# A change to a kernel

A Trainium2 kernel in raw Bass. Each change is traced through the code before it is run; then its result is given, and at the end why.

## The inputs

From the reference program:

~~~python
D_MODEL = 1024
BATCH = 1
SEQ = 256
DEPTH = 1
CHUNK = 64
N_META = 16
BLOCK = math.gcd(N_META, CHUNK)
N_MIXERS = 2
N_LAYERS_A = (DEPTH + N_MIXERS - 1) // N_MIXERS
N_LAYERS_B = DEPTH // N_MIXERS
EPS = 1e-6
D_FF = 2816
A_HEADS = 8
A_DK = D_MODEL // 2 // A_HEADS
A_DV = D_MODEL // A_HEADS
A_CONV = 4
A_QK = A_HEADS * A_DK
A_V = A_HEADS * A_DV
A_COLS = 2 * A_QK + 2 * A_V + 2 * A_HEADS
B_HEADS = 8
B_DK = 128
B_DV = D_MODEL // B_HEADS
B_F = B_HEADS * B_DK
B_I = B_HEADS * B_DV
B_COLS = 2 * B_F + 2 * B_I
DEPTH_2 = 2
HEAD_DIM = 64
N_ATT_HEADS = 8
ATT_WIDTH = N_ATT_HEADS * HEAD_DIM
N_CONV_GROUPS = 8
CONV_WIDTH = 512
MIX_WIDTH = ATT_WIDTH + CONV_WIDTH
IN_COLS = 4 * ATT_WIDTH + 4 * CONV_WIDTH
CONV_K = 3
DILATED_CONFIGS = ((128, 1), (512, 4), (2048, 16))
NUM_BUCKETS = 32
MAX_DISTANCE = 1024
Q_BLOCK = 128
_drawn_inputs = setup_inputs
def setup_inputs(seed=0):
    out = dict(first_inputs(seed))
    for name, value in second_inputs(seed + 1).items():
        if name != "x":
            out[name + "_2"] = value
    return out
def setup_inputs(seed=0):
    import zlib
    import numpy as np
    out = dict(_drawn_inputs(seed))
    spreads = {}
    factors = {'a_conv_b': 3.932, 'rel_bias_2': 3.425, 'post_norm_g_2': 4.11}
    for name, (base, spread) in spreads.items():
        noise = np.random.default_rng([zlib.crc32(name.encode()), seed]).standard_normal(out[name].shape)
        drawn = base * np.exp(spread * noise) if base else spread * noise
        out[name] = __import__('jax').numpy.asarray(drawn.astype(out[name].dtype))
    for name, factor in factors.items():
        out[name] = (out[name] * factor).astype(out[name].dtype)
    return out
~~~

## The kernel

This version passes the check below. Parts that the changes do not touch are left out, as marked.

~~~python
from contextlib import ExitStack
import numpy as np
import concourse.bass as bass
from concourse import mybir
F32 = mybir.dt.float32
F32R = mybir.dt.float32r
ALU = mybir.AluOpType
ACT = mybir.ActivationFunctionType
AX_X = mybir.AxisListType.X
P = 128
D = 1024
KT = D // P
S = 256
NMETA = 16
T = S + NMETA
DFF = 2816
NF = DFF // P
NH = 8
EPS = 1e-6
# ... lines 20 to 33 left out
V_C = V_CW2 + 24
V_GB = V_C + 8
NVEC = V_GB + 2
C_ID = 0
# ... lines 38 to 58 left out
    mult = (np.abs(rel) <= 64).astype(np.float64) + (rel % 4 == 0) + (rel % 16 == 0)
# ... lines 60 to 65 left out
        self.handle, self.count, self.at = handle, 0, {}
def tick(signal, event):
    signal.count += 1
    signal.at[event] = signal.count
    return signal.handle, 1
# ... lines 71 to 76 left out
def build(nc, xT, wst, wada, vec, cst, tab, rb, outT):
    ctx = ExitStack()
    with ctx:
        def sb(name, shape, dt=F32, c=ctx):
            return c.enter_context(nc.sbuf_tensor(name, shape, dt))
        NRAW, NW, NADR = 5, 5, 3
# ... lines 83 to 85 left out
        hT = sb("hT", [P, KT, T])
        u1 = sb("u1", [P, KT, T], F32R)
        u2 = sb("u2", [P, KT, T], F32R)
# ... lines 89 to 92 left out
        hyg = sb("hyg", [P, 2, T])
        wts = sb("wts", [P, 24])
        dz = sb("dz", [P, 256], F32R)
        sums = sb("sums", [P, 12])
# ... lines 97 to 102 stand in the diff
        gh = sb("gh", [P, 24])
        cact = sb("cact", [P, KT])
        mod = sb("mod", [P, 48])
# ... lines 106 to 110 left out
        rst = sb("rst", [P, 4])
        eps3 = sb("eps3", [P, 4])
        eps0 = sb("eps0", [P, 4])
        Bt = sb("Bt", [P, NH, 384])
        rbs = sb("rbs", [NH, 32])
        ps = ctx.enter_context(nc.psum_tensor("ps", [P, 8, 512], F32))
# ... lines 117 to 119 left out
        for n in (T, S):
# ... lines 121 to 128 left out
            if ax is None:
                ax = ExitStack()
                zp = sb("zp", [P, 2, T + 3], F32, ax)
                cv = sb("cv", [P, 2, T], F32, ax)
                qkA = sb("qk", [P, 8, T], F32, ax)
                vT = sb("vT", [P, 2, T], F32, ax)
                Vs = sb("Vs", [P, 3, NH, 130], F32, ax)
                SW = sb("SW", [P, 4, 640], F32, ax)
                ytm = sb("ytm", [P, 3, 2, P], F32, ax)
                og = sb("og", [P, NH, S], F32, ax)
# ... lines 139 to 149 left out
        qk, Vt, sg, Sb, PT, st_, at_, cu, cw_, m1, m2 = ([] for _ in range(11))
# ... lines 151 to 164 left out
        ident = cs[:, C_ID:C_ID + 128]
        ones = cs[:, C_ONE:C_ONE + 128]
        mk = cs[:, C_MASK:C_MASK + 272]
        r0 = tmp[:, 2, :]
# ... lines 169 to 173 left out
        gi, fx_, t1, t2, Fc, on = (g8[:, i, :] for i in range(6))
# ... lines 175 to 177 left out
        C_F, C_A, C_L = (0, 99), 66, (165, 205)
        NTOK, OFF = {"f0": T, "a": S, "f1": S, "l0": S}, {"f0": 0, "a": 16, "f1": 16, "l0": 16}
# ... lines 180 to 184 left out
        def tok_tiles(n):
            return [(0, 128), (128, 256)] + ([(256, 272)] if n == T else [])
# ... lines 187 to 196 left out
        def norm_gain(i, k):
            return vc[:, V_NG + 8 * i + k:V_NG + 8 * i + k + 1]
        def tap_of(l, tap, j):
            return vc[:, V_CW2 + 12 * l + 4 * tap + j:V_CW2 + 12 * l + 4 * tap + j + 1]
        def a_tap(tap, j):
            return vc[:, V_CW + 8 * tap + j:V_CW + 8 * tap + j + 1]
        signals = []
        def signal(name):
            signals.append(Signal(ctx.enter_context(nc.semaphore(name))))
            return signals[-1]
        s_raw = [signal(f"raw_landed{i}") for i in range(NRAW)]
        s_adr = [signal(f"adr_landed{i}") for i in range(NADR)]
        s_x = [signal(f"x_landed{i}") for i in range(4)]
        s_vec, s_cst, s_msk, s_fold = signal("vec_landed"), signal("cst_landed"), signal("msk_landed"), signal("fold_landed")
# ... lines 211 to 223 stand in the diff
        s_zero, s_cv, s_gate, s_acol, s_swm, s_swd, s_den, s_og = signal("zp_zeroed"), signal("conv_tap"), signal("gate_step"), signal("acol_made"), signal("sw_masked"), signal("sw_weighted"), signal("den_step"), signal("og_times_y")
        s_sb, s_max, s_rec, s_cu, s_tap, s_fin = signal("sb_made"), signal("max_made"), signal("rec_made"), signal("cu_zeroed"), signal("tap_made"), signal("out_made")
        s_eps, s_one, s_xacc, s_pow, s_bias, s_accy, s_accg = signal("eps_set"), signal("ones_set"), signal("x_sq_added"), signal("pow_made"), signal("bias_row"), signal("sq_added"), signal("sqg_added")
        s_hp, s_pad, s_nrm, s_m2, s_cp = signal("h_added_pool"), signal("pads_set"), signal("p_normalised"), signal("m2_made"), signal("conv_gated")
# ... lines 228 to 230 left out
        def at(s, event):
            return s.at.get(event, 1) if counting[0] else s.at[event]
        def read(key):
            b, k = bank[key]
            return s_bank[b].handle, k
        def reading(key):
            return s_bank[bank[key][0]].handle, 1
        def bank_of(key):
            return bank[key][0]
        def tensor(e):
            rot, spare, uses = [0], [], [0] * 8
            def place(key, b=None):
                if b is None:
                    b = spare.pop() if spare else rot[0] % 4
                    rot[0] += b < 4
                if uses[b]:
                    e.wait_ge(s_bank[b].handle, uses[b])
                uses[b] += 1
                bank[key] = (b, uses[b])
                return b
# ... lines 251 to 265 left out
            def dense(count):
                for _ in range(count):
                    e.matmul(ps[:, 4, 0:256], dz[:, 0:128], dz[:, :], start=True, stop=True)
# ... lines 269 to 271 left out
            def head(keys, c, x1, x2, n, high, low, order=range(KT), fill=6, hook=None):
                e.wait_ge(s_split.handle, c + len(keys))
                b_ = [place(key) for key in keys]
                dense(fill)
                for i, kt in enumerate(order):
                    if hook:
                        hook(i)
                    o = kt * P
                    last = i == KT - 1
                    e.wait_ge(*high(kt))
                    if last:
                        e.wait_ge(*low(kt))
                        for j, b in enumerate(b_):
                            m = products(ps[:, b, 0:n], c + j, kt, x1[:, kt, :], x2[:, kt, :], False, True)
                            m.then_inc(*tick(s_proj, keys[j]))
                            last_of[c + j] = keys[j]
                        break
                    for j, b in enumerate(b_):
                        e.matmul(ps[:, b, 0:n], w1[:, (c + j) % NW, o:o + P], x1[:, kt, :], start=i == 0, stop=False)
                        e.matmul(ps[:, b, 0:n], w2[:, (c + j) % NW, o:o + P], x1[:, kt, :], start=False, stop=False)
                    e.wait_ge(*low(kt))
                    for j, b in enumerate(b_):
                        e.matmul(ps[:, b, 0:n], w1[:, (c + j) % NW, o:o + P], x2[:, kt, :], start=False, stop=False)
                if len(keys) == 4:
                    spare.append(7)
# ... lines 297 to 302 left out
            def spread(key, b, n, col):
                b = place(key, b)
                for j, (a, z) in enumerate(sum_tiles(n)):
                    m = e.transpose(ps[:, b, a:z], col[0:z - a, j:j + 1].broadcast_to([z - a, P]),
                                    cs[0:z - a, C_ID:C_ID + z - a])
                m.then_inc(*tick(s_spread, key))
            def u_of(s):
                return (lambda k: (s_u1.handle, at(s_u1, (s, k)))), (lambda k: (s_u2.handle, at(s_u2, (s, k))))
# ... lines 311 to 316 left out
            def first_stage():
                x1, x2 = u1[:, :, :], u2[:, :, :]
# ... lines 319 to 392 left out
            def mixer_out(s, c, x1, x2, high, low, order, hook=None):
                keys = [("out", s, j) for j in range(KT)]
# ... lines 395 to 413 left out
            def both_scales(s, n, rows_of_gains=False):
                if rows_of_gains:
                    gain_rows(0)
                    dense(1)
                e.wait_ge(s_pow.handle, at(s_pow, ("r1", s)))
                spread(("r1", s), 6, n, rst)
                if rows_of_gains:
                    gain_rows(1)
                    dense(3)
                else:
                    dense(6)
                e.wait_ge(s_pow.handle, at(s_pow, ("r2", s)))
                spread(("r2", s), 5, n, rst2)
            def gain_rows(half):
                b = place(("grow", half))
                e.wait_ge(s_G.handle, at(s_G, ("GP", 1)))
                for j in range(4):
                    k = 4 * half + j
                    m = e.transpose(ps[:, b, 128 * j:128 * j + 128], GP2[:, 1, k:k + 1].broadcast_to([P, P]), ident)
                m.then_inc(*tick(s_grow, half))
# ... lines 434 to 439 stand in the diff
                    for j, (a, z) in enumerate(tok_tiles(T)):
                        m = e.transpose(ps[0:z - a, b, 128 * j:128 * j + 128], vT[:, h % 2, a:z], ident)
                    m.then_inc(*tick(s_vtr, h))
                def gate_block(h):
                    block(("og", h), c + 17 + h, x1[:, :, 16:T], x2[:, :, 16:T], S)
                def weights(k):
                    e.wait_ge(s_gate.handle, at(s_gate, "nM"))
                    b = place(("mask", k), 4)
# ... lines 448 to 451 left out
                    m.then_inc(*tick(s_mask, k))
                    e.wait_ge(s_qkA.handle, at(s_qkA, 4 + k))
# ... lines 454 to 460 left out
                    m.then_inc(*tick(s_score, ("a", k)))
                def sums_over_keys(h):
                    e.wait_ge(*read(("score", h)))
                    if h == NH - 1:
                        e.wait_ge(*read(("vt", h)))
                    b = place(("num", h), None if h < NH - 2 else 5 + 2 * (h % 2))
                    for t, parts in enumerate(((0, 256), (128, 384, 512))):
                        for j, o in enumerate(parts):
                            m = e.matmul(ps[:, b, 130 * t:130 * t + 129], SW[:, h % 4, o:o + 128], Vs[:, j, h, 0:129],
                                         start=j == 0, stop=j == len(parts) - 1, skip_group_check=True)
                    m.then_inc(*tick(s_num, h))
                def output(h):
                    e.wait_ge(*read(("num", h)))
                    b = place(("y", h), 6)
                    for t in range(2):
# ... lines 476 to 485 stand in the diff
                b = place(("gt",), 6)
                for j, (a, z) in enumerate(tok_tiles(T)):
                    e.transpose(ps[0:z - a, b, 8 * j:8 * j + 8], t1[:, a:z], cs[0:8, C_ID:C_ID + 8])
# ... lines 489 to 491 left out
                m.then_inc(*tick(s_gtr, 0))
# ... lines 493 to 509 left out
            def second_stage():
                x1, x2 = u1[:, :, 0:S], u2[:, :, 0:S]
# ... lines 512 to 514 left out
                def spread_scale(i):
                    if i == KT // 2:
                        e.wait_ge(s_pow.handle, at(s_pow, ("r2", "a")))
                        spread(("r2", "a"), 5, S, rst2)
                keys = [("in", 1, i) for i in range(2 * NF)]
# ... lines 520 to 522 left out
            def attention(l):
                x1, x2 = u1[:, :, 0:S], u2[:, :, 0:S]
# ... lines 525 to 551 left out
                keys = [("qk", l, j) for j in range(8)]
# ... lines 553 to 578 left out
            def token_outputs():
# ... lines 580 to 597 left out
                early = KT - NW
# ... lines 599 to 603 left out
                        last_of[c + i] = ("tok", i, 1, 1)
                rows_of_h(0)
                for i in range(early, KT):
                    products_of(i, 1)
# ... lines 608 to 614 stand in the diff
            both_scales("f1", S)
            attention(0)
            mixer_out("l0", C_L[0] + 32, m1[0], m2[0], lambda k: (s_m1.handle, at(s_m1, (0, k))),
                      lambda k: (s_m2.handle, at(s_m2, (0, k))), ORDER)
            both_scales("l0", S, True)
            attention(1)
            token_outputs()
        def scalar(e):
            made = [0]
            def split_to(c):
                while made[0] <= min(c, NCHUNK - 1):
                    k = made[0]
                    made[0] += 1
                    e.wait_ge(s_raw[k % NRAW].handle, 16 * (k // NRAW + 1))
                    if k >= NW:
                        e.wait_ge(s_proj.handle, at(s_proj, last_of[k - NW]))
                    e.copy(w1[:, k % NW, :], raw[:, k % NRAW, :]).then_inc(*tick(s_upper, k))
            def proj(key):
                e.wait_ge(s_proj.handle, at(s_proj, key))
            def out_of(key, n=S):
                return ps[:, bank_of(key), 0:n]
# ... lines 636 to 698 left out
            def mixer_out(s, c):
                for j in range(KT):
# ... lines 701 to 710 left out
                    e.mul(y, src, gain).then_inc(*reading(key))
            def gain_rows():
                for half in range(2):
                    e.wait_ge(s_grow.handle, at(s_grow, half))
                    e.copy(grow[:, 512 * half:512 * half + 512], ps[:, bank_of(("grow", half)), :]).then_inc(
                        *reading(("grow", half)))
            def normalised(s, n, shift):
                for k in range(KT):
                    e.wait_ge(*(read(("r2", s)) if k == KT - 1 else (s_tmp.handle, at(s_tmp, (s, k)))))
                    nxt = {"f0": "a", "f1": "l0", "l0": "l1"}[s]
                    if shift is None:
                        e.copy(u1[:, k, 0:n], tmp[:, k % 4, 0:n]).then_inc(*tick(s_u1, (nxt, k)))
                    else:
                        e.activation(u1[:, k, 0:n], tmp[:, k % 4, 0:n], ACT.Identity, bias=shift(k)).then_inc(
# ... lines 725 to 747 stand in the diff
                    if j == 3:
                        e.wait_ge(s_gact.handle, at(s_gact, "abs"))
                        e.activation(t2, t1, ACT.Exp, scale=-1.0).then_inc(*tick(s_gact, "exp"))
                        e.wait_ge(s_gact.handle, at(s_gact, "exp"))
                        e.activation(t1, t2, ACT.Ln, bias=cs[0:8, C_ONE:C_ONE + 1]).then_inc(*tick(s_gact, "ln"))
                    e.wait_ge(s_cv.handle, at(s_cv, (j, 2)))
                    e.activation(qkA[:, j, :], cv[:, i, :], ACT.Silu, bias=vc[:, V_CB + j:V_CB + j + 1]).then_inc(
                        *tick(s_qkA, j))
                e.wait_ge(s_acol.handle, at(s_acol, "acol"))
                e.activation(emc[:, :, :], ps[:, 6, 32:48].rearrange("p (t h) -> p t h", h=8), ACT.Exp,
# ... lines 758 to 765 stand in the diff
                        e.wait_ge(*(read(("mask", k)) if i else (s_swm.handle, at(s_swm, h))))
                        for j, (_, o, ta, te, np_) in enumerate(COL):
                            w = SW[0:np_, h % 4, o:o + te - ta]
                            m = e.activation(w, w, ACT.Exp, bias=acol[0:np_, j, h:h + 1])
                        m.then_inc(*tick(s_sw, h))
                def sums_over_keys(h):
# ... lines 772 to 774 left out
                    b = bank_of(("num", h))
                    e.mul(ytm[:, h % 3, 0, :], ps[:, b, 0:128], den[:, h % 3, 2:3])
                    m = e.mul(ytm[:, h % 3, 1, :], ps[:, b, 130:258], den[:, h % 3, 3:4])
                    m.then_inc(*reading(("num", h)))
                def output(h):
                    e.wait_ge(*read(("y", h)))
                    e.copy(y1[:, h, :], og[:, h, :]).then_inc(*tick(s_y1, h))
# ... lines 782 to 787 stand in the diff
                    if 0 < h < NH - 2:
                        output(h - 1)
                    sums_over_keys(h)
                    if h % 2 == 0 and h < NH - 2:
                        weights(h // 2 + 1)
                for h in (5, 6, 7):
# ... lines 794 to 803 stand in the diff
                    proj(key)
                    if before:
                        e.wait_ge(*read(before))
                    e.activation(cw_[l][:, 4, :], out_of(key), ACT.Tanh, scale=0.5).then_inc(*tick(s_tanh, key))
                def split_mix(k, src):
                    e.copy(m1[l][:, k, :], src).then_inc(*tick(s_m1, (l, k)))
                split_to(c + NW - 1)
                for j in range(8):
                    if j > 3:
                        split_to(c + j + NW - 1)
                    proj(("qk", l, j))
                    b = bank_of(("qk", l, j))
                    e.copy(qk[l][:, j, :], ps[:, b, S - 1::-1] if j < 4 else ps[:, b, 0:S]).then_inc(*reading(("qk", l, j)))
# ... lines 817 to 834 left out
                for i in range(21):
# ... lines 836 to 853 left out
                    elif p_ == 0:
                        proj(key)
                        if k > 1:
                            e.wait_ge(*read(("g", l, i - 3)))
                        e.copy(cw_[l][:, 0, :], out_of(key)).then_inc(*reading(key))
            def token_outputs():
                split_to(NCHUNK - 1)
                for t in range(2):
                    for hf in range(2):
                        proj(("tok", KT - 1, t, hf))
                        e.activation(ygf[:, 1024 * t + 512 * hf:1024 * t + 512 * hf + 512], ps[:, bank_of(("tok", t, hf)), :],
                                     ACT.Square, scale=1.0 / 32,
                                     accum_out=st4[:, 2 * t + hf:2 * t + hf + 1]).then_inc(*tick(s_osq, (t, hf)))
            def shift_of(l):
                return lambda k: mod[:, 24 * l + k:24 * l + k + 1]
# ... lines 869 to 877 stand in the diff
            ffn_out(1, "f1", S)
            normalised("f1", S, shift_of(0))
            attention(0)
# ... lines 881 to 883 left out
            normalised("l0", S, shift_of(1))
            attention(1)
            token_outputs()
        def vector(e):
            made, added = [0], [0]
            def split_to(c):
                while made[0] <= min(c, NCHUNK - 1):
                    k = made[0]
                    made[0] += 1
                    e.wait_ge(s_upper.handle, k + 1)
                    e.tensor_tensor(w2[:, k % NW, :], raw[:, k % NRAW, :], w1[:, k % NW, :].bitcast(F32),
                                    ALU.subtract).then_inc(*tick(s_split, k))
            def proj(key):
                e.wait_ge(s_proj.handle, at(s_proj, key))
            def out_of(key, n=S):
                return ps[:, bank_of(key), 0:n]
# ... lines 900 to 973 left out
                e.tensor_copy(msh[:, 0:3], sst[:, 0:3]).then_inc(*tick(s_stat, ("msh", "x")))
                e.tensor_scalar(eps0[:, 0:3], sst[:, 0:3], EPS, None, ALU.mult).then_inc(*tick(s_stat, ("eps", "x")))
                split_to(6)
                e.wait_ge(s_spread.handle, at(s_spread, ("r1", "x")))
                e.tensor_copy(r0, ps[:, 6, 0:T]).then_inc(*reading(("r1", "x")))
# ... lines 979 to 1035 left out
            def first_scale(s, n, eps_of):
                tt = sum_tiles(n)
                e.wait_ge(s_colsum.handle, at(s_colsum, ("sum", s) if s[0] == "f" else ("sq", s, 7)))
                if eps_of is None:
                    m = e.tensor_scalar(sst[:, 0:2], ps[:, 7, 0:4:2], EPS, None, ALU.add)
                else:
                    m = e.tensor_tensor(sst[:, 0:2], ps[:, 7, 0:4:2], eps_of[:, 0:2], ALU.add)
                    if n == T:
                        m = e.tensor_tensor(sst[0:16, 2:3], ps[0:16, 7, 4:5], eps_of[0:16, 2:3], ALU.add)
                m.then_inc(*tick(s_stat, ("sst", s)))
                e.wait_ge(s_stat.handle, at(s_stat, ("sst", s)))
                e.reciprocal(inv[:, 0:len(tt)], sst[:, 0:len(tt)]).then_inc(*tick(s_stat, ("inv", s)))
                e.wait_ge(s_stat.handle, at(s_stat, ("inv", s)))
                for j, (a, z) in enumerate(tt):
                    m = e.tensor_scalar(msq[0:z - a, j:j + 1], ps[0:z - a, 7, 2 * j + 1:2 * j + 2], inv[0:z - a, j:j + 1],
                                        msh[0:z - a, j:j + 1], ALU.mult, ALU.add)
                m.then_inc(*reading(("sum", s)))
            def second_scale(s, n):
                tt = sum_tiles(n)
                e.wait_ge(s_pow.handle, at(s_pow, ("r1", s)))
                e.wait_ge(s_colsum.handle, at(s_colsum, ("sumc", s)))
                e.wait_ge(*read(("sum", s)))
                for j, (a, z) in enumerate(tt):
                    m = e.tensor_scalar(msq[0:z - a, j:j + 1], ps[0:z - a, 5, j:j + 1], rst[0:z - a, j:j + 1],
                                        msq[0:z - a, j:j + 1], ALU.mult, ALU.add)
                m.then_inc(*reading(("sumc", s)))
                e.wait_ge(*read(("sumc", s)))
                e.tensor_scalar(msh[:, 0:len(tt)], msq[:, 0:len(tt)], EPS, None, ALU.max).then_inc(*tick(s_stat, ("max", s)))
            def scaled(s, k, n):
                m = e.tensor_tensor(yg[:, k, 0:n], yg[:, k, 0:n], ps[:, 6, 0:n], ALU.mult)
                if k == KT - 1:
                    m.then_inc(*reading(("r1", s)))
                else:
                    m.then_inc(*tick(s_scaled, (s, k)))
            def h_added(s, k, n):
                h = hT[:, k, OFF[s]:OFF[s] + n]
                e.wait_ge(s_scaled.handle, at(s_scaled, (s, k)))
                e.tensor_tensor(h, h, yg[:, k, 0:n], ALU.add).then_inc(*tick(s_hd, (s, k)))
            def normalised(s, nxt, n, gain, shift, eps_of):
# ... lines 1075 to 1086 left out
                for k in range(KT):
# ... lines 1088 to 1094 left out
                    if k == 0:
                        e.wait_ge(s_spread.handle, at(s_spread, ("r2", s)))
                    if k in (0, 4):
                        e.wait_ge(s_hd.handle, at(s_hd, (s, k)))
                    else:
                        e.wait_ge(s_hp.handle, at(s_hp, (s, k)))
                    m = e.scalar_tensor_tensor(tmp[:, k % 4, 0:n], hT[:, k, OFF[s]:OFF[s] + n], gain(k), ps[:, 5, 0:n],
                                               ALU.mult, ALU.mult)
                    if k == KT - 1:
                        m.then_inc(*reading(("r2", s)))
                    else:
                        m.then_inc(*tick(s_tmp, (s, k)))
                    if k:
                        lower(k - 1)
# ... lines 1109 to 1121 stand in the diff
                        e.tensor_scalar(fx_, fx_, vc[0:8, V_GB + 1:V_GB + 2], None, ALU.add).then_inc(*tick(s_gate, "f"))
                    elif stage == 2:
                        e.wait_ge(s_gact.handle, at(s_gact, "ln"))
                        e.scalar_tensor_tensor(t2, fx_, 0.0, t1, ALU.min, ALU.subtract).then_inc(*tick(s_gate, "lf"))
                        e.memset(on, 1.0).then_inc(*tick(s_gate, "on"))
                        e.wait_ge(s_gate.handle, at(s_gate, "on"))
                        e.tensor_tensor_scan(Fc, on, t2, 0.0, ALU.mult, ALU.add).then_inc(*tick(s_gate, "F"))
                        e.wait_ge(s_gate.handle, at(s_gate, "F"))
                        e.tensor_tensor(t1, gi, Fc, ALU.subtract).then_inc(*tick(s_gate, "a"))
                        e.wait_ge(s_gate.handle, at(s_gate, "a"))
                        e.tensor_tensor_scan(t2, on, t1, 0.0, ALU.mult, ALU.max).then_inc(*tick(s_gate, "M"))
                    elif stage == 3:
                        e.wait_ge(s_gate.handle, at(s_gate, "M"))
                        e.tensor_scalar(rows[:, 0, :], t2[:, 16:T], -1.0, None, ALU.mult).then_inc(*tick(s_gate, "-M"))
                        e.tensor_tensor(rows[:, 1, :], Fc[:, 16:T], t2[:, 16:T], ALU.add).then_inc(*tick(s_gate, "m"))
                        e.memset(nM3[:, :].bitcast(F32), 0.0).then_inc(*tick(s_gate, "0"))
                        e.wait_ge(s_gate.handle, at(s_gate, "0"))
                        e.tensor_copy(nM3[0:8, :], rows[:, 0, :]).then_inc(*tick(s_gate, "hi"))
                        e.wait_ge(s_gate.handle, at(s_gate, "hi"))
                        e.tensor_tensor(rows[:, 2, :], rows[:, 0, :], nM3[0:8, :].bitcast(F32), ALU.subtract).then_inc(
                            *tick(s_gate, "rest"))
                        e.wait_ge(s_gate.handle, at(s_gate, "rest"))
                        e.tensor_copy(nM3[32:40, :], rows[:, 2, :])
                        e.tensor_copy(hi_[:, :], rows[:, 2, :]).then_inc(*tick(s_gate, "mid"))
                        e.wait_ge(s_gate.handle, at(s_gate, "mid"))
# ... lines 1147 to 1174 stand in the diff
                e.tensor_copy(acol[:, 0:2, :], ps[:, 6, 0:16].rearrange("p (j h) -> p j h", h=8))
                e.tensor_copy(acol[0:16, 2, :], ps[0:16, 6, 16:24]).then_inc(*tick(s_acol, "acol"))
                e.wait_ge(*read(("gt",)))
                e.tensor_scalar(emc[:, :, :], emc[:, :, :], 2.0, None, ALU.mult).then_inc(*tick(s_acol, "emc"))
                def weights(k):
                    e.wait_ge(s_mask.handle, at(s_mask, k))
                    for i in range(2):
# ... lines 1182 to 1187 left out
                        m.then_inc(*(reading(("mask", k)) if i else tick(s_swm, h)))
                def weighted(k):
                    e.wait_ge(s_score.handle, at(s_score, ("a", k)))
# ... lines 1191 to 1197 left out
                def denominators(h):
# ... lines 1199 to 1205 left out
                    if h > 2:
                        e.wait_ge(*read(("num", h - 3)))
                    e.reciprocal(den[:, h % 3, 2:4], d).then_inc(*tick(s_den, (h, 2)))
                def output(h):
                    e.wait_ge(s_ytr.handle, at(s_ytr, h))
                    e.scalar_tensor_tensor(og[:, h, :], og[:, h, :], 1.0, ps[:, 6, 0:S], ALU.add, ALU.mult).then_inc(
                        *reading(("y", h)))
                    if h:
                        lower(h - 1)
                def lower(h):
# ... lines 1216 to 1229 stand in the diff
                    if h % 2 == 0 and h < NH - 2:
                        weights(h // 2 + 1)
                        weighted(h // 2 + 1)
                for h in (5, 6, 7):
                    output(h)
# ... lines 1235 to 1261 stand in the diff
                e.memset(cu[l][:, 0:1], 0.0)
                e.memset(cu[l][:, S + 1:S + 2], 0.0).then_inc(*tick(s_cu, l))
                e.wait_ge(s_cu.handle, at(s_cu, l))
                def scores(k):
                    e.wait_ge(s_score.handle, at(s_score, (l, k)))
                    if l == 0 and k == 0:
                        e.wait_ge(s_btile.handle, 16 * NH)
                    for i in range(2):
# ... lines 1270 to 1274 left out
                        e.scalar_tensor_tensor(Sb[l][:, x, 1, :], ps[:, b, S:2 * S], 0.125, Bt[:, h, 128:384], ALU.mult,
                                               ALU.add).then_inc(*reading(("s", l, h)))
                        e.wait_ge(*read(("s", l, h)))
# ... lines 1278 to 1330 left out
            def token_outputs():
                split_to(NCHUNK - 1)
                for t in range(2):
                    gy = [ygf[:, 1024 * t + 512 * hf:1024 * t + 512 * hf + 512] for hf in range(2)]
                    def weighed_half(hf):
                        e.wait_ge(s_osq.handle, at(s_osq, (t, hf)))
                        e.tensor_tensor(gy[hf], ps[:, bank_of(("tok", t, hf)), :], grow[:, 512 * hf:512 * hf + 512],
                                        ALU.mult).then_inc(*reading(("tok", t, hf)))
                    e.wait_ge(*read(("grow", 1)))
                    weighed_half(0)
                    e.wait_ge(s_osq.handle, at(s_osq, (t, 1)))
                    e.scalar_tensor_tensor(sst[:, t:t + 1], st4[:, 2 * t:2 * t + 1], EPS, st4[:, 2 * t + 1:2 * t + 2],
                                           ALU.add, ALU.add).then_inc(*tick(s_stat, ("tok", t)))
                    weighed_half(1)
                    e.wait_ge(s_pow.handle, at(s_pow, ("tok", t)))
                    e.wait_ge(s_hrow.handle, at(s_hrow, t))
                    for hf in range(2):
                        e.wait_ge(*read(("tok", t, hf)))
                        e.scalar_tensor_tensor(gy[hf], gy[hf], rst[:, t:t + 1], ps[:, 4 + 2 * t + hf, :], ALU.mult,
                                               ALU.add).then_inc(*tick(s_fin, (t, hf)))
# ... lines 1351 to 1359 stand in the diff
            layer_gains(1)
            attention(0)
            split_to(C_L[0] + 36)
            mixer_out("l0", C_L[0] + 32)
            normalised("l0", "l1", S, lambda k: G2[:, 1, k:k + 1], lambda k: mod[:, 24 + k:25 + k], None)
            attention(1)
            token_outputs()
        def gpsimd(e):
            def first_input():
                e.memset(eps3[:, :], -0.5).then_inc(*tick(s_eps, 0))
                e.memset(msh[:, :], 1.0).then_inc(*tick(s_one, "msh"))
# ... lines 1371 to 1375 left out
                e.tensor_tensor(rst[:, :], sst[:, :], eps3[:, :], ALU.pow).then_inc(*tick(s_one, "rst"))
# ... lines 1377 to 1382 left out
                e.tensor_tensor(rst[:, 0:3], sst[:, 0:3], eps3[:, 0:3], ALU.pow).then_inc(*tick(s_pow, ("r1", "x")))
# ... lines 1384 to 1402 left out
            def first_power(s, n):
                nt = len(sum_tiles(n))
                e.wait_ge(s_stat.handle, at(s_stat, ("sst", s)))
                e.tensor_tensor(rst[:, 0:nt], sst[:, 0:nt], eps3[:, 0:nt], ALU.pow).then_inc(*tick(s_pow, ("r1", s)))
            def second_power(s, n):
                nt = len(sum_tiles(n))
                e.wait_ge(s_stat.handle, at(s_stat, ("max", s)))
                e.tensor_tensor(rst2[:, 0:nt], msh[:, 0:nt], eps3[:, 0:nt], ALU.pow).then_inc(*tick(s_pow, ("r2", s)))
            def h_added(s, n, ks):
                for k in ks:
                    h = hT[:, k, OFF[s]:OFF[s] + n]
                    e.wait_ge(*(read(("r1", s)) if k == KT - 1 else (s_scaled.handle, at(s_scaled, (s, k)))))
                    e.tensor_tensor(h, h, yg[:, k, 0:n], ALU.add).then_inc(*tick(s_hp, (s, k)))
            def boundary(s, n):
                first_power(s, n)
                second_power(s, n)
                h_added(s, n, (1, 2, 3, 5, 6, 7))
            def attention(l):
# ... lines 1421 to 1426 left out
                def split_mix(k, src):
                    e.wait_ge(s_m1.handle, at(s_m1, (l, k)))
                    e.tensor_tensor(m2[l][:, k, :], src, m1[l][:, k, :].bitcast(F32), ALU.subtract).then_inc(
                        *tick(s_m2, (l, k)))
                for i in range(21):
# ... lines 1432 to 1438 left out
                    if 4 <= i < 20 and p_ == 3:
                        e.wait_ge(*read(("g", l, i)))
                        e.tensor_tensor(cw_[l][:, 2, :], cw_[l][:, 2, :], cw_[l][:, 3, :], ALU.mult).then_inc(
                            *tick(s_cp, (l, k - 1)))
# ... lines 1443 to 1450 stand in the diff
            e.memset(SW[:, :, 512:640], 0.0).then_inc(*tick(s_pad, "SW"))
            e.wait_ge(s_pad.handle, at(s_pad, "SW"))
            e.memset(Vs[:, :, :, 128:129], 2.0).then_inc(*tick(s_pad, "last"))
            first_power("a", S)
            h_added("a", S, (2,))
            second_power("a", S)
            h_added("a", S, (3, 5, 6, 7))
            squares("f1", S)
            boundary("f1", S)
# ... lines 1460 to 1462 left out
            for t in range(2):
                e.wait_ge(s_stat.handle, at(s_stat, ("tok", t)))
                e.tensor_tensor(rst[:, t:t + 1], sst[:, t:t + 1], eps3[:, t:t + 1], ALU.pow).then_inc(*tick(s_pow, ("tok", t)))
# ... lines 1466 to 1594 left out
~~~

## The check

Each version is built for the chip and then run in the instruction-level simulator with its race detector on. The run must end, and the outputs must be finite and agree with the reference within bounds. A version can fail by a data race, a semaphore race, a deadlock, NaN or inf, wrong values, a read of memory that it has not written, or a refusal by the build. The simulator fills memory that was never written with NaN and refuses most reads of bytes that still belong to an earlier tile.

## Change 1, to the kernel above

~~~diff
--- before.py
+++ after.py
@@ -97,6 +97,7 @@
         msh = sb("msh", [P, 4])
         msq = sb("msq", [P, 4])
         rst2 = sb("rst2", [P, 4])
+        rv = sb("rv", [P, 4])
         tmp = sb("tmp", [P, 4, T])
         vc = sb("vc", [P, NVEC])
         cs = sb("cs", [P, NCONST])
@@ -211,13 +212,13 @@
         s_tab, s_rb, s_brow, s_btile = signal("tab_landed"), signal("rb_landed"), signal("bias_stored"), signal("bias_landed")
         s_out = signal("out_stored")
         s_proj, s_colsum, s_spread, s_ada = signal("proj_done"), signal("colsum_done"), signal("spread_done"), signal("ada_summed")
-        s_vtr, s_gtr, s_mask, s_score = signal("v_transposed"), signal("gates_transposed"), signal("mask_spread"), signal("scores_done")
+        s_vtr, s_rvtr, s_gtr, s_mask, s_score = signal("v_transposed"), signal("scale_transposed"), signal("gates_transposed"), signal("mask_spread"), signal("scores_done")
         s_num, s_ytr, s_ptr, s_val = signal("numerators_done"), signal("y_transposed"), signal("p_transposed"), signal("values_done")
         s_grow, s_hrow = signal("gain_rows_done"), signal("h_rows_done")
         s_bank = [signal(f"bank{b}_read") for b in range(8)]
         s_upper, s_u1, s_h1, s_si = signal("w1_made"), signal("u1_made"), signal("h1_made"), signal("silu_made")
         s_sq, s_sqg, s_tanh, s_y1, s_m1 = signal("sq_made"), signal("sqg_made"), signal("tanh_made"), signal("y1_made"), signal("m1_made")
-        s_zp, s_qkA, s_gact, s_sw, s_exp, s_osq = signal("zp_copied"), signal("qk_made"), signal("log_gate"), signal("sw_exp"), signal("exp_made"), signal("out_squared")
+        s_cvm, s_qkA, s_gact, s_sw, s_exp, s_osq = signal("cv_begun"), signal("qk_made"), signal("log_gate"), signal("sw_exp"), signal("exp_made"), signal("out_squared")
         s_split, s_u2, s_h2, s_y2 = signal("w2_made"), signal("u2_made"), signal("h2_made"), signal("y2_made")
         s_dz, s_wts, s_cact, s_gh, s_first, s_acc, s_part, s_mod = signal("dz_made"), signal("wts_made"), signal("cact_made"), signal("gh_made"), signal("x_squares"), signal("ada_added"), signal("ada_folded"), signal("mod_made")
         s_hy, s_stat, s_scaled, s_hd, s_tmp, s_G = signal("hy_made"), signal("norm_step"), signal("y_scaled"), signal("h_added_dve"), signal("tmp_made"), signal("gains_made")
@@ -434,6 +435,19 @@
             def mlstm():
                 x1, x2 = u1[:, :, :], u2[:, :, :]
                 c = C_A
+                dense(4)
+                e.wait_ge(s_pow.handle, at(s_pow, ("r1", "f0")))
+                spread(("r1", "f0"), 6, T, rst)
+                def spread_scale(i):
+                    if i == KT // 2:
+                        e.wait_ge(s_pow.handle, at(s_pow, ("r2", "f0")))
+                        spread(("r2", "f0"), 5, T, rst2)
+                def scale_columns():
+                    b = place(("rv",), 6)
+                    e.wait_ge(*read(("r2", "f0")))
+                    for j, (a, z) in enumerate(tok_tiles(T)):
+                        m = e.transpose(ps[0:z - a, b, 128 * j:128 * j + 128], r0[:, a:z], ident)
+                    m.then_inc(*tick(s_rvtr, 0))
                 def v_transpose(h):
                     e.wait_ge(*read(("v", h)))
                     b = place(("vt", h), None if h >= NH - 2 else 4 + h % 2)
@@ -476,10 +490,12 @@
                         m = e.transpose(ps[:, b, 128 * t:128 * t + 128], ytm[:, h % 3, t, :], ident)
                     m.then_inc(*tick(s_ytr, h))
                 keys = [("gates",)] + [(x, j) for j in range(8) for x in ("qk", "v")]
-                head(keys[:3], c, x1, x2, T, *u_of("a"))
+                head(keys[:3], c, x1, x2, T, *u_of("a"), hook=spread_scale)
                 for j in range(8):
                     if j:
                         block(("qk", j), c + 1 + 2 * j, x1, x2, T)
+                        if j == 1:
+                            scale_columns()
                         block(("v", j), c + 2 + 2 * j, x1, x2, T)
                         v_transpose(j - 1)
                 e.wait_ge(s_gate.handle, at(s_gate, "m"))
@@ -608,7 +624,6 @@
                 rows_of_h(1)
             first_stage()
             ffn_out(0, "f0", T)
-            both_scales("f0", T)
             mlstm()
             second_stage()
             ffn_out(1, "f1", S)
@@ -725,23 +740,30 @@
                             *tick(s_u1, (nxt, k)))
             def mlstm():
                 c = C_A
-                e.wait_ge(s_zero.handle, 1)
+                def v_scaled(h):
+                    b = bank_of(("vt", h))
+                    e.wait_ge(s_vtr.handle, at(s_vtr, h))
+                    if h == 0:
+                        e.wait_ge(s_pad.handle, at(s_pad, "last"))
+                        e.wait_ge(*read(("rv",)))
+                    for j, n in enumerate((P, P, NMETA)):
+                        m = e.mul(Vs[0:n, j, h, 0:128], ps[0:n, b, 128 * j:128 * j + 128], rv[0:n, j:j + 1])
+                    m.then_inc(*reading(("vt", h)))
                 split_to(c + NW - 1)
                 for j in range(8):
                     i = j % 2
                     if j:
                         split_to(c + 1 + 2 * j + NW - 1)
-                    proj(("qk", j))
-                    if j > 1:
-                        e.wait_ge(s_cv.handle, at(s_cv, (j - 2, 2)))
-                    e.copy(zp[:, i, 3:3 + T], out_of(("qk", j), T)).then_inc(*tick(s_zp, j))
-                    e.mul(cv[:, i, :], out_of(("qk", j), T), a_tap(3, j)).then_inc(*reading(("qk", j)))
+                    e.wait_ge(*read(("qk", j)))
+                    e.mul(cv[:, i, :], zp[:, i, 3:3 + T], a_tap(3, j)).then_inc(*tick(s_cvm, j))
                     if j:
                         split_to(c + 2 + 2 * j + NW - 1)
                     proj(("v", j))
                     if j > 1:
                         e.wait_ge(s_vtr.handle, at(s_vtr, j - 2))
                     e.copy(vT[:, i, :], out_of(("v", j), T)).then_inc(*reading(("v", j)))
+                    if j:
+                        v_scaled(j - 1)
                     if j == 2:
                         e.wait_ge(s_gate.handle, at(s_gate, "f"))
                         e.activation(t1, fx_, ACT.Abs).then_inc(*tick(s_gact, "abs"))
@@ -758,8 +780,8 @@
                              scale=-1.0).then_inc(*reading(("gt",)))
                 def gate_block(h):
                     split_to(c + 17 + h + NW - 1)
-                    proj(("og", h))
-                    e.activation(og[:, h, :], out_of(("og", h)), ACT.Tanh, scale=0.5).then_inc(*reading(("og", h)))
+                    e.wait_ge(*read(("og", h)))
+                    e.activation(og[:, h, :], og[:, h, :], ACT.Tanh, scale=0.5).then_inc(*tick(s_tanh, ("og", h)))
                 def weights(k):
                     for i in range(2):
                         h = 2 * k + i
@@ -782,6 +804,7 @@
                 gate_block(0)
                 weights(0)
                 gate_block(1)
+                v_scaled(7)
                 for h in range(NH):
                     if h < NH - 2:
                         gate_block(h + 2)
@@ -794,10 +817,10 @@
                     output(h)
                 split_to(c + 29)
                 mixer_out("a", c + 25)
-            def weighed():
+            def weighed(s, nxt, n, g):
                 for k in range(KT):
-                    e.wait_ge(*((s_hd.handle, at(s_hd, ("a", k))) if k in (0, 1, 4) else (s_hp.handle, at(s_hp, ("a", k)))))
-                    e.mul(u1[:, k, 0:S], hT[:, k, 16:16 + S], norm_gain(4, k)).then_inc(*tick(s_u1, ("f1", k)))
+                    e.wait_ge(*((s_hd.handle, at(s_hd, (s, k))) if k in (0, 1, 4) else (s_hp.handle, at(s_hp, (s, k)))))
+                    e.mul(u1[:, k, 0:n], hT[:, k, OFF[s]:OFF[s] + n], norm_gain(g, k)).then_inc(*tick(s_u1, (nxt, k)))
             def attention(l):
                 c = C_L[l]
                 def tanh_of(key, before):
@@ -869,9 +892,9 @@
             first_input()
             ffn_in(0, T)
             ffn_out(0, "f0", T)
-            normalised("f0", T, None)
+            weighed("f0", "a", T, 2)
             mlstm()
-            weighed()
+            weighed("a", "f1", S, 4)
             split_to(C_F[1] + NW - 1)
             e.wait_ge(s_spread.handle, at(s_spread, ("r1", "a")))
             ffn_in(1, S)
@@ -1109,13 +1132,14 @@
                 lower(KT - 1)
             def mlstm():
                 c = C_A
-                e.wait_ge(s_spread.handle, at(s_spread, ("r2", "f0")))
                 e.memset(zp[:, :, 0:3], 0.0).then_inc(*tick(s_zero, 0))
-                split_to(c + NW - 1)
                 proj(("gates",))
+                e.wait_ge(*read(("r2", "f0")))
                 b = bank_of(("gates",))
-                e.tensor_scalar(gi, ps[0:8, b, 0:T], vc[0:8, V_GB:V_GB + 1], None, ALU.add).then_inc(*tick(s_gate, "i"))
-                e.tensor_copy(fx_, ps[32:40, b, 0:T]).then_inc(*reading(("gates",)))
+                e.tensor_tensor(gi, ps[0:8, b, 0:T], r0[0:8, :], ALU.mult).then_inc(*tick(s_gate, "zi"))
+                e.tensor_tensor(fx_, ps[32:40, b, 0:T], r0[32:40, :], ALU.mult).then_inc(*reading(("gates",)))
+                e.wait_ge(s_gate.handle, at(s_gate, "zi"))
+                e.tensor_scalar(gi, gi, vc[0:8, V_GB:V_GB + 1], None, ALU.add).then_inc(*tick(s_gate, "i"))
                 def log_gates(stage):
                     if stage == 0:
                         e.wait_ge(*read(("gates",)))
@@ -1147,28 +1171,29 @@
                         e.tensor_tensor(nM3[64:72, :], rows[:, 2, :], hi_[:, :].bitcast(F32), ALU.subtract)
                         e.wait_ge(s_msk.handle, 16)
                         e.tensor_copy(e3[:, :], cs[0:72, C_E3:C_E3 + 8]).then_inc(*tick(s_gate, "nM"))
-                def v_copied(h):
-                    b = bank_of(("vt", h))
-                    e.wait_ge(s_vtr.handle, at(s_vtr, h))
-                    if h == 0:
-                        e.wait_ge(s_pad.handle, at(s_pad, "last"))
-                    e.tensor_copy(Vs[:, 0:2, h, 0:128], ps[:, b, 0:256].rearrange("p (j v) -> p j v", v=128))
-                    e.tensor_copy(Vs[0:16, 2, h, 0:128], ps[0:16, b, 256:384]).then_inc(*reading(("vt", h)))
                 for j in range(8):
                     i = j % 2
                     if j:
                         split_to(c + 1 + 2 * j + NW - 1)
-                    e.wait_ge(s_zp.handle, at(s_zp, j))
+                    proj(("qk", j))
+                    if j > 1:
+                        e.wait_ge(s_cv.handle, at(s_cv, (j - 2, 2)))
+                    e.tensor_tensor(zp[:, i, 3:3 + T], out_of(("qk", j), T), r0, ALU.mult).then_inc(*reading(("qk", j)))
+                    if j == 1:
+                        e.wait_ge(s_rvtr.handle, 1)
+                        e.tensor_copy(rv[:, 0:2], ps[:, 6, 0:256:128])
+                        e.tensor_copy(rv[0:16, 2:3], ps[0:16, 6, 256:257]).then_inc(*reading(("rv",)))
                     for tap in range(3):
                         if tap == 0:
-                            e.wait_ge(*read(("qk", j)))
+                            if j == 0:
+                                e.wait_ge(s_zero.handle, 1)
+                            e.wait_ge(s_cvm.handle, at(s_cvm, j))
                         else:
                             e.wait_ge(s_cv.handle, at(s_cv, (j, tap - 1)))
                         e.scalar_tensor_tensor(cv[:, i, :], zp[:, i, tap:tap + T], a_tap(tap, j), cv[:, i, :], ALU.mult,
                                                ALU.add).then_inc(*tick(s_cv, (j, tap)))
                     if j:
                         split_to(c + 2 + 2 * j + NW - 1)
-                        v_copied(j - 1)
                     if 2 <= j < 6:
                         log_gates(j - 2)
                 e.wait_ge(s_gtr.handle, 1)
@@ -1216,14 +1241,19 @@
                     e.wait_ge(s_y1.handle, at(s_y1, h))
                     e.tensor_tensor(y2[:, h, :], og[:, h, :], y1[:, h, :].bitcast(F32), ALU.subtract).then_inc(
                         *tick(s_y2, h))
+                def gate_scaled(h):
+                    proj(("og", h))
+                    e.tensor_tensor(og[:, h, :], out_of(("og", h)), r0[:, 16:T], ALU.mult).then_inc(*reading(("og", h)))
                 split_to(c + 17 + NW - 1)
+                gate_scaled(0)
                 weights(0)
                 weighted(0)
                 split_to(c + 18 + NW - 1)
-                v_copied(7)
+                gate_scaled(1)
                 for h in range(NH):
                     if h < NH - 2:
                         split_to(c + 19 + h + NW - 1)
+                        gate_scaled(h + 2)
                     if 0 < h < NH - 2:
                         output(h - 1)
                     denominators(h)
@@ -1235,27 +1265,31 @@
                 lower(7)
                 split_to(c + 29)
                 mixer_out("a", c + 25)
-            def weighed():
-                first_scale("a", S, None)
-                e.wait_ge(s_spread.handle, at(s_spread, ("r1", "a")))
-                e.wait_ge(*read(("out", "a", KT - 1)))
+            def weighed(s, nxt, n, g, c, eps_of):
+                first_scale(s, n, eps_of)
+                e.wait_ge(s_spread.handle, at(s_spread, ("r1", s)))
+                e.wait_ge(*read(("out", s, KT - 1)))
                 for k in range(-1, KT):
                     if k < KT - 1:
-                        scaled("a", k + 1, S)
+                        scaled(s, k + 1, n)
                         if k + 1 in (0, 1, 4):
-                            h_added("a", k + 1, S)
+                            h_added(s, k + 1, n)
                     if k < 0:
                         continue
-                    e.wait_ge(s_u1.handle, at(s_u1, ("f1", k)))
-                    e.scalar_tensor_tensor(u2[:, k, 0:S], hT[:, k, 16:16 + S], norm_gain(4, k), u1[:, k, 0:S].bitcast(F32),
-                                           ALU.mult, ALU.subtract).then_inc(*tick(s_u2, ("f1", k)))
+                    e.wait_ge(s_u1.handle, at(s_u1, (nxt, k)))
+                    e.scalar_tensor_tensor(u2[:, k, 0:n], hT[:, k, OFF[s]:OFF[s] + n], norm_gain(g, k),
+                                           u1[:, k, 0:n].bitcast(F32), ALU.mult, ALU.subtract).then_inc(*tick(s_u2, (nxt, k)))
                     if k == 1:
-                        second_scale("a", S)
-                        e.wait_ge(s_stat.handle, at(s_stat, ("max", "a")))
-                        e.tensor_scalar(eps0[:, 0:2], msh[:, 0:2], EPS, None, ALU.mult).then_inc(*tick(s_stat, ("eps", "a")))
-                split_to(C_F[1] + NW - 1)
-                e.wait_ge(s_spread.handle, at(s_spread, ("r2", "a")))
-                e.tensor_copy(r0[:, 0:S], ps[:, 5, 0:S]).then_inc(*reading(("r2", "a")))
+                        second_scale(s, n)
+                        if s == "a":
+                            e.wait_ge(s_stat.handle, at(s_stat, ("max", "a")))
+                            e.tensor_scalar(eps0[:, 0:2], msh[:, 0:2], EPS, None, ALU.mult).then_inc(
+                                *tick(s_stat, ("eps", "a")))
+                split_to(c + NW - 1)
+                e.wait_ge(s_spread.handle, at(s_spread, ("r2", s)))
+                if s == "a":
+                    e.wait_ge(*read(("og", NH - 1)))
+                e.tensor_copy(r0[:, 0:n], ps[:, 5, 0:n]).then_inc(*reading(("r2", s)))
             def attention(l):
                 c = C_L[l]
                 split_to(c + 11 + NW - 1)
@@ -1351,9 +1385,9 @@
             first_input()
             ffn_in(0, T)
             ffn_out(0, "f0", T)
-            normalised("f0", "a", T, lambda k: norm_gain(2, k), None, eps0)
+            weighed("f0", "a", T, 2, C_A, eps0)
             mlstm()
-            weighed()
+            weighed("a", "f1", S, 4, C_F[1], None)
             ffn_in(1, S)
             ffn_out(1, "f1", S)
             normalised("f1", "l0", S, lambda k: G2[:, 0, k:k + 1], lambda k: mod[:, k:k + 1], eps0)
@@ -1443,8 +1477,11 @@
             first_input()
             bias_rows()
             squares("f0", T)
-            boundary("f0", T)
-            e.wait_ge(s_spread.handle, at(s_spread, ("r2", "f0")))
+            first_power("f0", T)
+            h_added("f0", T, (2,))
+            second_power("f0", T)
+            h_added("f0", T, (3, 5, 6, 7))
+            e.wait_ge(s_spread.handle, at(s_spread, ("r1", "f0")))
             e.wait_ge(s_zero.handle, 1)
             e.memset(Vs[:, 2, :, :], 0.0).then_inc(*tick(s_pad, "V"))
             e.memset(SW[:, :, 256:368], 0.0)
~~~

### Trace

Step 1. Hunks in diff order.
- New SBUF `rv` [128,4], 16 bytes a partition.
- New signal `s_rvtr`; `s_zp` becomes `s_cvm`.
- PE `mlstm` gains `dense(4)`, the r1 spread (bank 6), hook `spread_scale` (bank 5) and `scale_columns` (bank 6, `s_rvtr`). The old `both_scales("f0", T)` goes.
- ACT: `v_scaled` writes `Vs`; the `zp` copy leaves ACT; the tanh runs on `og` in place; `weighed` takes parameters.
- DVE: gates, q/k and og are multiplied by `r0`; `v_copied` goes; `gate_scaled` is new; `weighed` replaces `normalised` for f0.
- GpSimd: `boundary("f0")` is split so that `h_added` 2 precedes `second_power`; the padding waits for r1, then `s_zero`.

Step 2. Algebra. `u1+u2` now hold gain times h without the token scale.
- q/k is scaled before the convolution: `zp[...] = out*r0`, with zeros in columns 0:3, so each tap sees scaled tokens.
- Gates are scaled and only then get their bias, the i bias at once and the f bias at `fx_, fx_, vc[...]`.
- V is scaled per token in `Vs`, while column 128 stays 2.0.
- og takes `r0[:, 16:T]`, the 256 real tokens.

All four users of the projection carry the factor exactly once.

Step 3. Does the f0 boundary make progress? PE waits for pow r1. GpSimd `first_power` needs `sst`, which DVE writes in `first_scale("f0", T, eps0)`, its third column under `n == T`. After the r1 spread, DVE runs k=-1: scaled(0), h_added(0). k=0: scaled(1), h_added(1), then waits for u1 0; ACT waits `s_hd` for 0, 1 and 4. k=1: scaled(2), u2 1, `second_scale`, which ticks "max". GpSimd has `h_added(2)` first, met by scaled(2), then `second_power`. k=2 waits for u1 2, hence hp 2: available. k=3: scaled(4), h_added(4). k=6: scaled(7) ticks `read(r1)`, which GpSimd's k=7 awaits. The hd set {0,1,4} and hp set {2,3,5,6,7} cover all eight.

Step 4. Can the head and the r2 spread deadlock? `head` first waits for `s_split` to reach 69. DVE reaches `split_to(c + NW - 1)` = 70 after its k loop and before waiting for r2. ACT makes w1 70 once chunk 65, the last f0 chunk, is projected. PE then passes i=0..3, and at i=4 spreads r2 after pow r2, which needs only k=1 of DVE. Bank 5's earlier `sumc` read precedes that pow. DVE then copies `r0` and runs into `mlstm`. No cycle exists.

Step 5. `r0` is `tmp[:, 2, :]`. The f0 copy into it precedes DVE's reads in program order, but a same-engine read needs a wait: `e.wait_ge(*read(("r2", "f0")))` stands before the gate products. The `zp` and `gate_scaled` reads come after it. PE's transposes have their own wait on that event. Overwriting in `weighed("a")`: PE's reads finished before `s_rvtr`, which DVE waited for; the last DVE read is guarded by `read(("og", NH - 1))`. Which hidden code also touches `tmp` is not visible; no printed line in between writes slot 2.

Step 6. `scale_columns`. Every row of `r0` is the scale per token, so transposing `r0[:, a:z]` gives equal columns: tokens 0–127 at column 0, 128–255 at 128, 256–271 at 256 on 16 partitions. `ps[:, 6, 0:256:128]` picks columns 0 and 128; column 256 goes to `rv[0:16, 2:3]`. ACT reads `rv[0:n, j:j+1]` with n = 128, 128, 16: only written bytes. Bank 6 is placed after the r1 read, and gt after the rv read. DVE awaits `s_rvtr` at j=1, after `zp` for qk 1; PE issues it after block qk 1. Closed.

Step 7. The `zp`/`cv` loop.
- j=0: DVE writes zp 0; ACT awaits `read(("qk",0))`, writes cv 0, ticks `s_cvm`; DVE awaits it and, for the padding, `s_zero`.
- j=2: DVE waits for cv(0,2), and had passed cvm 0, so both readers of slot 0 are finished. ACT's overwrite of cv 0 stands behind `read(("qk", 2))`, which DVE gives after passing cvm 1; ACT issued that tick behind its own Silu 0, which waited for cv(0,2).
- j=7 repeats with slot 1.

ACT's dropped `s_zero` wait is implied by `read(("qk",0))`, which DVE gives after that memset. ACT issues its splits for j before waiting for DVE, so no cross-wait forms.

Step 8. `Vs` changed writers. Besides the bank wait in `place`, `sums_over_keys(h)` on PE waits only for `read(("score", h))`, a DVE event, except at h=7. Formerly DVE wrote `Vs`, so that wait covered it. Does it still? ACT issues v_scaled(0..6) inside the loop, at j=1..7, before `emc` and `weights(0)`. PE's `weights(k)` waits `s_qkA` 4+k: for k=0 that covers v_scaled(0..3) alone, too little for later heads taken by themselves. h=0,1 need 0,1: covered; k=1 covers 0..4 and needs 2,3; k=2 covers 0..5 and needs 4,5; k=3 covers Silu 7, after v_scaled(6), and needs 6. h=7 has its own `read(("vt", h))`. The Trainium skill calls ScalarE's queue strict FIFO, and PE's own earlier waits precede each sum. Every head is thus ordered, through PE itself.

Step 9. vt banks. vt 0..5 alternate 4 and 5; vt 2 needs vt 0 read, done by ACT at j=1, and PE issues vt 2 at j=3. vt 6 and 7 rotate. `v_scaled(7)` needs vtr 7 only. `vT` reuse keeps `s_vtr` j-2. Padding: ACT waits `s_pad` "last" before the first write, so the GpSimd zeroing is ordered.

Step 10. og. DVE writes, ACT tanhs after `read(("og",h))`, DVE's `output(h)` reads. No direct wait on `s_tanh` there: is it covered? ACT's gate_block(h) precedes sums_over_keys(h), whose num read PE awaits before y; DVE awaits `s_ytr`. For h=7 the gate is at trip 5. Covered. DVE awaits `proj(("og", h+2))` before denominators(h); PE's call order is in lines left out, but ACT waited for the same projections in the same places earlier, and split 87 and up is made before each. Either natural PE order proceeds.

Step 11. Operand rules. Each new DVE product takes one PSUM and one SBUF input, as the Trainium skill's PSUM page allows; `ps[32:40]` pairs with `r0[32:40]`. ACT scale by a [P,1] column is the form already used with `den`. GpSimd touches no PSUM. Padding after r1 and `s_zero`: `s_zero` follows DVE's r2 wait, so nothing weakens.

Step 12. `dense(4)` now precedes the r1 wait and writes bank 4 unplaced. Printed placements in bank 4 are vt and mask, both later; hidden earlier users cannot be judged.

Step 13. No fault found. The riskiest access is PE reading `Vs`, now written by ACT; it is closed by `e.wait_ge(s_qkA.handle, at(s_qkA, 4 + k))` and, for h=7, `read(("vt", h))`. The forecast is that the version passes, with the residue in hidden PE order and bank 4.

Verdict before the run: it passes the check (chance of passing: 83 in 100).

### Result

The version passed the check. It also gave the right result on a Trainium2 chip.

## Why change 1 passed

A near version deadlocked:

~~~text
DeadlockException: Deadlock detected!
simulate(): machine quiescent with 26 timeline(s) still parked — deadlock:
  core 0 I-11269: parked on SemWait { wait: SyncWait { sync_type: semaphore, id: 177, ant_name: Some("zp_zeroed"), wait_mode: sem_ge_imm, wait_value: Some(1), wait_reg: None }, receive_overhead_ns: 35 }
  core 0 I-257: parked on SemWait { wait: SyncWait { sync_type: semaphore, id: 159, ant_name: Some("w2_made"), wait_mode: sem_ge_imm, wait_value: Some(71), wait_reg: None }, receive_overhead_ns: 0 }
[cut]
~~~

From that version to this one:

~~~diff
--- before.py
+++ after.py
@@ -750,5 +750,4 @@
                         m = e.mul(Vs[0:n, j, h, 0:128], ps[0:n, b, 128 * j:128 * j + 128], rv[0:n, j:j + 1])
                     m.then_inc(*reading(("vt", h)))
-                e.wait_ge(s_zero.handle, 1)
                 split_to(c + NW - 1)
                 for j in range(8):
@@ -1187,4 +1186,6 @@
                     for tap in range(3):
                         if tap == 0:
+                            if j == 0:
+                                e.wait_ge(s_zero.handle, 1)
                             e.wait_ge(s_cvm.handle, at(s_cvm, j))
                         else:
~~~

The easiest break is the start of `mlstm` on the Scalar and Vector queues. The Vector engine now runs `split_to(c + NW - 1)` inside `weighed`, before it reaches `e.memset(zp[:, :, 0:3], 0.0)`. With c = 66 and NW = 5 that goes to chunk 70, so it waits until `s_upper` counts 71. Only the Scalar engine's own `split_to(c + NW - 1)` is printed as making those chunks at this point.

In the near version the Scalar engine first waited for `s_zero`, and the Vector engine could not tick it without those chunks. The message shows a timeline parked on "zp_zeroed" at 1, which matches, and another on "w2_made" at 71, a count only the blocked Vector split can give. The Vector wait itself is likely in the cut part.

This version drops that wait; the Scalar engine reads only `zp[:, i, 3:3 + T]`, so it needs no padding. The Vector engine, which reads columns 0:3, waits itself at `if j == 0:`. The Trainium skill says same-engine order alone does not make a Vector read after write safe.

In the earlier kernel `e.memset(zp...)` stood before `mlstm`'s own split, so the Scalar wait could be met. The deciding rule comes from the code: no wait may precede the work its signaller needs.

The trace in hindsight. The forecast was right. Step 4 came nearest to deciding it: it traced both splits to 70 but left the removed Scalar `s_zero` wait out of the cycle. Step 7 noticed the dropped wait only as an ordering question.

Step 7 is false in "ACT issues its splits for j before waiting for DVE": for j from 1 to 7 the split to `c + 2 + 2 * j + NW - 1` comes after `e.wait_ge(*read(("qk", j)))`. The first split of each trip does precede it, and the Vector engine's matching second split follows its taps, so no cycle arises.

Steps 5, 10 and 12 left hidden lines open; the pass settles their doubts for the simulator: other uses of `tmp`, the order of projections, and bank 4.

To carry over. When a chunk-preparing call on one engine moves ahead of a signal, check that the engine feeding those chunks does not wait for that signal before it makes them, and keep the wait on the engine that reads the signalled bytes.
